# A change to a kernel

A Trainium2 kernel in Tile. Each change is traced through the code before it is run; then its result is given, and at the end why.

## The inputs

From the reference program:

~~~python
D_MODEL = 2048
BATCH = 1
SEQ = 256
DEPTH = 1
D_MIX = D_MODEL
D_SSD = D_MIX // 2
SSD_HEAD_DIM = 64
SSD_HEADS = D_SSD // SSD_HEAD_DIM
SSD_GROUPS = 2
SSD_HEADS_PER_GROUP = SSD_HEADS // SSD_GROUPS
SSD_STATE = 128
SSD_CONV = 5
SSD_CHUNK = 128
SSD_CONV_DIM = D_SSD + 2 * SSD_GROUPS * SSD_STATE
D_POOL = D_MIX - D_SSD
POOL_WINDOWS = (2, 4, 8, 16)
POOL_GROUPS = len(POOL_WINDOWS)
POOL_GROUP_DIM = D_POOL // POOL_GROUPS
D_IN_PROJ = D_SSD + SSD_CONV_DIM + 2 * SSD_HEADS + D_POOL
D_FF = 5632
FFN_CONV = 3
D_PLE = 256
EPS = 1e-6
kernel_name = "hybrid_ssd_pool_convglu_encoder_block"
F32 = jnp.float32
_drawn_inputs = setup_inputs
def setup_inputs(seed: int = 0) -> dict:
    key = jax.random.key(seed)
    ks = jax.random.split(key, 24)
    nrm = lambda k, shape, s: jax.random.normal(k, shape, F32) * s
    gain = lambda k: 1.0 + 0.02 * jax.random.normal(k, (DEPTH, D_MODEL), F32)
    dt0 = jnp.exp(jax.random.uniform(ks[6], (DEPTH, 2, SSD_HEADS), F32,
                                     np.log(1e-3).astype(np.float32), np.log(1e-1).astype(np.float32)))
    dt_bias = dt0 + jnp.log(-jnp.expm1(-dt0))
    return {
        "x": jax.random.normal(ks[0], (BATCH, SEQ, D_MODEL), F32),
        "p": jax.random.normal(ks[1], (DEPTH, BATCH, SEQ, D_PLE), F32),
        "mix_norm_pre": gain(ks[2]),
        "mix_norm_post": gain(ks[3]),
        "w_in": nrm(ks[4], (DEPTH, D_MODEL, D_IN_PROJ), D_MODEL ** -0.5),
        "ssd_conv_w": nrm(ks[5], (DEPTH, SSD_CONV, SSD_CONV_DIM), SSD_CONV ** -0.5),
        "ssd_conv_b": nrm(ks[7], (DEPTH, SSD_CONV_DIM), 0.02),
        "ssd_dt_bias": dt_bias,
        "ssd_a_log": jnp.log(jax.random.uniform(ks[8], (DEPTH, 2, SSD_HEADS), F32, 1.0, 16.0)),
        "ssd_d": 1.0 + 0.1 * jax.random.normal(ks[9], (DEPTH, SSD_HEADS), F32),
        "ssd_norm": 1.0 + 0.02 * jax.random.normal(ks[10], (DEPTH, D_SSD), F32),
        "pool_w": nrm(ks[11], (DEPTH, POOL_GROUPS, POOL_GROUP_DIM, POOL_GROUP_DIM), POOL_GROUP_DIM ** -0.5),
        "pool_scale": 1.0 + 0.1 * jax.random.normal(ks[12], (DEPTH, D_POOL), F32),
        "w_out": nrm(ks[13], (DEPTH, D_MIX, D_MODEL), D_MIX ** -0.5),
        "ffn_norm_pre": gain(ks[14]),
        "ffn_norm_post": gain(ks[15]),
        "w_ffn_up": nrm(ks[16], (DEPTH, D_MODEL, 2 * D_FF), D_MODEL ** -0.5),
        "ffn_conv_w": nrm(ks[17], (DEPTH, FFN_CONV, D_FF), FFN_CONV ** -0.5),
        "ffn_conv_b": nrm(ks[18], (DEPTH, D_FF), 0.02),
        "w_ffn_down": nrm(ks[19], (DEPTH, D_FF, D_MODEL), D_FF ** -0.5),
        "ple_norm_pre": gain(ks[20]),
        "w_ple_gate": nrm(ks[21], (DEPTH, D_MODEL, D_MODEL), D_MODEL ** -0.5),
        "w_ple": nrm(ks[22], (DEPTH, D_PLE, D_MODEL), D_PLE ** -0.5),
        "ple_norm_post": gain(ks[23]),
    }
def setup_inputs(seed=0):
    import zlib
    import numpy as np
    out = dict(_drawn_inputs(seed))
    spreads = {}
    factors = {'mix_norm_pre': 2.885,
     'mix_norm_post': 4.029,
     'ssd_conv_b': 3.502,
     'ssd_norm': 5.457,
     'ffn_norm_pre': 3.78,
     'ffn_norm_post': 18.029,
     'ffn_conv_b': 5.53,
     'ple_norm_pre': 32.761,
     'ple_norm_post': 91.025,
     'ssd_d': 25.444}
    for name, (base, spread) in spreads.items():
        noise = np.random.default_rng([zlib.crc32(name.encode()), seed]).standard_normal(out[name].shape)
        drawn = base * np.exp(spread * noise) if base else spread * noise
        out[name] = __import__('jax').numpy.asarray(drawn.astype(out[name].dtype))
    for name, factor in factors.items():
        out[name] = (out[name] * factor).astype(out[name].dtype)
    return out
~~~

## The kernel

This version passes the check below. Parts that the changes do not touch are left out, as marked.

~~~python
from contextlib import ExitStack, contextmanager, nullcontext
import numpy as np
import concourse.bacc as bacc
import concourse.bass as bass
import concourse.tile as tile
from concourse import mybir
from concourse.bass_utils import run_bass_kernel_spmd
from concourse.masks import make_identity
F32 = mybir.dt.float32
F32R = mybir.dt.float32r
AF = mybir.ActivationFunctionType
ALU = mybir.AluOpType
ORDERED = (mybir.EngineType.Activation, mybir.EngineType.DVE, mybir.EngineType.SP)
P = 128
L = 256
D = 2048
NK = D // P
DSSD = 1024
H = 16
# ... lines 20 to 31 left out
V_MIX, V_SCW, V_SCB, V_SN, V_PS, V_FN = 0, 16, 76, 88, 96, 104
V_FCW, V_PN, V_FCB, V_N = 120, 252, 268, 312
def pool_matrix():
    m = np.zeros((len(WINDOWS), L, L), np.float32)
    for gi, k in enumerate(WINDOWS):
        for t in range(L):
            lo, hi = max(t - k // 2, 0), min(t + (k - k // 2), L)
# ... lines 39 to 41 left out
def build(nc, a, out):
    x = a["x"][0]
    w_dtu, w_xbc, w_z, w_out, w_up = a["w_dtu"], a["w_xbc"], a["w_z"], a["w_out_"], a["w_up"]
    w_down, w_gate, w_ple = a["w_down"], a["w_gate"], a["w_ple_"]
    out = out[0]
    with tile.TileContext(nc) as tc, \
            tc.tile_pool(name="const", bufs=1) as cp, \
            tc.tile_pool(name="weights", bufs=1) as wp, \
            tc.tile_pool(name="pages", bufs=1) as gp, \
            tc.tile_pool(name="small", bufs=1) as sp, \
            tc.tile_pool(name="dram", bufs=1, space=bass.MemoryType.DRAM) as dp, \
            ExitStack() as early, \
            tc.tile_pool(name="pmain", bufs=6, space=bass.MemoryType.PSUM) as pm, \
            tc.tile_pool(name="pmisc", bufs=2, space=bass.MemoryType.PSUM) as pc:
        def ins(r):
            return getattr(r, "ins", r)
        def page(name, dtype=F32):
            return gp.tile([P, 2048], dtype, tag="pg", bufs=13, name=name)
        def mid(name, dtype=F32):
            return gp.tile([P, 1024], dtype, tag="mid", bufs=3, name=name)
        def tiny(name, n=2):
            return sp.tile([P, n], F32, tag="tiny", bufs=40, name=name)
        def main(name):
            return [pm.tile([P, 512], F32, tag="main", name=f"{name}_{i}") for i in range(2)]
        def misc(name):
            return pc.tile([P, 512], F32, tag="misc", name=name)
        def mm(o, lhsT, rhs, start, stop):
            last["pe"] = ins(nc.tensor.matmul(o, lhsT, rhs, start=start, stop=stop, skip_group_check=True))
        ep = early.enter_context(tc.tile_pool(name="early", bufs=1))
# ... lines 71 to 74 left out
        r0 = wp.tile([P, 2048], F32, tag="raw", bufs=3, name="dtur0")
# ... lines 76 to 79 left out
        acc, acc2 = [main(f"dtu{t}") for t in range(2)], main("dtu2")
# ... lines 81 to 87 left out
        def load(dst, src, ahead=False):
# ... lines 89 to 100 left out
        def vec(i):
            return xt[0][:, i:i + 1] if i < V_SCW else vt[:, i - V_SCW:i - V_SCW + 1]
        spare, ready = {}, {}
# ... lines 104 to 106 left out
        def split(name, src, nel, cuts=()):
            if name in ready:
                return ready.pop(name)
            if name in spare:
                hi, lo = spare.pop(name)
            else:
                hi, lo = weight_pair(name)
            for c0, c1 in zip((0, *cuts), (*cuts, nel)):
                s = slice(c0, c1)
                if (name, c0) != ("dtu0", 0):
                    last["act"] = ins(nc.scalar.copy(hi[:, s], src[:, s]))
                last["dve"] = ins(nc.vector.tensor_sub(lo[:, s], src[:, s], hi[:, s].bitcast(F32)))
            return hi, lo
        def raw(name, src=None):
            r = wp.tile([P, 2048], F32, tag="raw", bufs=3, name=name)
            if src is not None:
                last["dma"] = load(r, src, not name.startswith(IN_ORDER))
            return r
        class Panel:
            def __init__(self, name, nk=NK):
                self.hi = [page(f"{name}h{i}", F32R) for i in range(0, nk, 8)]
                self.lo = [page(f"{name}l{i}", F32R) for i in range(0, nk, 8)]
            def __call__(self, k):
                s = slice((k % 8) * L, (k % 8 + 1) * L)
                return self.hi[k // 8][:, s], self.lo[k // 8][:, s]
        class Pairs:
            def __init__(self, name):
                self.pages = [page(f"{name}{i}", F32R) for i in range(0, NK, 4)]
# ... lines 135 to 139 left out
        def put(dst, src, scale):
            hi, lo = dst
            return (ins(nc.scalar.activation(hi, src, AF.Identity, scale=scale)),
                    ins(nc.vector.scalar_tensor_tensor(lo, src, scale, hi.bitcast(F32),
                                                       op0=ALU.mult, op1=ALU.subtract)))
        LOW_LAST = (0, 2), (1,)
        IN_ORDER = ('dn1',)
        work = []
        chain = {}
        @contextmanager
        def in_order():
            block = nc.cur_bb.bb.instructions
            seen = {i.name for i in block}
            yield
            for i in block:
                if i.name in seen or i.engine not in ORDERED:
                    continue
                if i.engine in chain:
                    tc.add_manual_dep(i, chain[i.engine].name,
                                      mybir.DependencyInfo(mybir.DependencyClass.NoSync, mybir.DependencyReason.DATA),
                                      reason="in_order")
                chain[i.engine] = i
        def aside():
            for job in (work.pop(0) if work else ()):
                job()
        def columns(acc):
            c = 0
            for o in acc:
                yield o, c
                c += o.shape[-1]
        def block_sums(name, w, c0, k, held):
            pg = []
            def fetch():
                r = page(f"{name}b{c0}_{k}")
                pg.append(r)
                load(r, w[c0 // 1024, k // 2])
            def add():
                add_blocks(pg[0])
                if held:
                    sums_[name, c0, k] = pg[0], True
            def store():
                if not held:
                    t = dp.tile([P, 2048], F32, tag=f"{name}s{c0}_{k}", bufs=1, name=f"{name}s{c0}_{k}")
                    nc.gpsimd.dma_start(t, pg[0])
                    sums_[name, c0, k] = t, False
# ... lines 185 to 204 stand in the diff
                last["dma"] = load(r[:, 512:], w[c0 // 1024, k0 // 2][:, 512:], not name.startswith(IN_ORDER))
                t, held = sums_[stage, c0, k0]
                if not held:
                    t = lp.tile([P, 2048], F32, tag="own", bufs=1, name=f"{name}t") if name == "gt18" else page(f"{name}t")
                    last["dma"] = load(t, sums_[stage, c0, k0][0], not name.startswith((*IN_ORDER, "gt18")))
            else:
                r = t = raw(f"{name}r", w[c0 // 1024, k0 // 2])
                if stage in APART:
                    t = page(f"{name}t")
                    add_blocks(r, t)
            b11 = split(f"{name}a", r[:, 512:1024], 512)
            b2 = split(f"{name}b", r[:, 1024:], 1024)
            if r is t:
                add_blocks(r)
            t42 = split(f"{name}d", t[:, 1024:], 1024)
            t31 = split(f"{name}c", t[:, :1024], 1024)
            for x, (wh, wl), c, o, own in (
                    ("a11", b11, 0, alt[0], True), ("a12", b2, 0, acc[0][0], False), ("a22", t42, 0, acc[1][0], False),
                    ("s4", b2, 512, acc[0][1], False), ("s2", t42, 512, alt[3], True), ("s1", t31, 512, alt[1], True),
                    ("s3", t31, 0, alt[2], True)):
                xh, xl = a_[x]
                for q, (xx, ww) in enumerate(((xh, wh), (xh, wl), (xl, wh))):
                    mm(o, xx, ww[:, c:c + 512], own and start and q == 0, own and stop and q == 2)
        def combine(name, acc, alt, cut):
            m = [mid(f"{name}v{i}") for i in range(2)]
            p1, s16, s165, s167 = (m[i // 2][:, i % 2 * 512:(i % 2 + 1) * 512] for i in range(4))
            add, sub = nc.vector.tensor_add, nc.vector.tensor_sub
            nc.scalar.copy(p1, alt[0])
            sub(s16, p1, alt[3])
            add(acc[0][0], acc[0][0], p1)
            add(s165, alt[1], s16)
            sub(acc[0][1], acc[0][1], s165)
            add(s167, alt[2], s16)
            add(acc[1][0], acc[1][0], s167)
            add(s165, alt[2], s165)
# ... lines 240 to 245 left out
        def token_major(name, w, c0, ks, get, acc, tail=1, fast=(), alt=None, sums=None, at=()):
            group, held, nu = [], [], len(ks) // 2
            for u in range(nu):
                if u in at:
                    at[u]()
                k0 = ks[2 * u]
                if u in fast:
                    if u == fast[0]:
                        alt = alt + [misc(f"{name}s{i}") for i in (2, 3)]
                    seven_products(f"{name}{k0}", name[:2], w, k0, c0, sums(k0), acc, alt, u == fast[0], u == fast[-1])
                    continue
                r = None if f"{name}{k0}_0" in ready else raw(f"{name}r{k0}", w[c0 // 1024, k0 // 2])
                for j in range(2):
                    group.append((k0 + j, *split(f"{name}{k0}_{j}", r and r[:, j * 1024:(j + 1) * 1024], 1024)))
                if fast and fast[0] < u < fast[-1]:
                    with tc.issue_after(last["act"]):
                        get(k0)
                if u < nu - tail or tail == 1:
                    order = [(t, o, g, q) for t in range(2) for o in columns(acc[t]) for g in group for q in range(3)] \
                        if u == nu - 1 or u - 1 in fast[-1:] else \
                        [(t, o, g, q) for g in group for t in range(2) for q in range(3) for o in columns(acc[t])]
                else:
                    order = [(0, o, g, q) for o in columns(acc[0]) for g in group for q in range(3)]
                    held.extend(group)
                    if u == nu - 1:
                        order += [(1, o, g, q) for o in columns(acc[1]) for g in held for q in range(3)]
                for t, (o, c), (k, wh, wl), q in order:
                    xh, xl = (v[:, t * P:(t + 1) * P] for v in get(k))
                    xx, ww = ((xh, wh), (xh, wl), (xl, wh))[q]
                    c = (c + 512 * (k + 1)) % 1024
                    mm(o, xx, ww[:, c:c + o.shape[-1]], k == ks[0] and q == 0, k == ks[-1] and q == 2)
                if u - 1 in fast[-1:]:
                    combine(name, acc, alt, tail > 1)
                group = []
                aside()
            if nu in at:
                at[nu]()
        def feature_pairs(n, part, get, acc):
            wh, wl = part
            for kk in range(4):
                k = 4 * n + kk
                for f in range(2):
                    s = slice(kk * 256 + f * P, kk * 256 + (f + 1) * P)
                    mm(acc[f], wh[:, s], get.both(k), k == 0, False)
                    mm(acc[f][:, L:], wl[:, s], get(k)[0], False, k == NK - 1)
        def total(o, acc):
            for f in range(2):
                nc.scalar.copy(o[:, f * L:(f + 1) * L], acc[f][:, L:])
                nc.vector.tensor_add(o[:, f * L:(f + 1) * L], o[:, f * L:(f + 1) * L], acc[f][:, :L])
        def rms(name, parts, scale, n=1):
            base = EPS
            for i, q in enumerate(parts):
                m = tiny(f"{name}m{i}", n)
                nc.gpsimd.tensor_scalar(m, q, scale, base, op0=ALU.mult, op1=ALU.add)
# ... lines 300 to 303 left out
        def panel_part(name, pan, src, vcol, k0, k1):
            first = None
            for k in range(k0, k1, 2):
                ps = misc(f"{name}t{k}")
                for j in range(2):
                    for t in range(2):
                        nc.tensor.transpose(ps[:, (2 * j + t) * P:(2 * j + t + 1) * P],
                                            src[t][:, (k + j) * P:(k + j + 1) * P], ident)
                for j in range(2):
                    done = put(pan(k + j), ps[:, j * L:(j + 1) * L], vec(vcol + k + j))
                    first = first or done
            return first
        def row_rstd(name, src):
            r = []
            for t in range(2):
                q = tiny(f"{name}q{t}", 1)
                junk = page(f"{name}j{t}")
                nc.scalar.activation(junk, src[t], AF.Square, accum_out=q)
                r.append(rms(f"{name}{t}", [q], 1.0 / D))
            return r
        def along_tokens(name, r):
            rb = sp.tile([P, L], F32, tag="rb", bufs=1, name=name)
            ps = misc(f"{name}p")
            for t in range(2):
                w = mid(f"{name}w{t}")
                nc.vector.tensor_copy(w[:, :P], r[t][:, 0:1].to_broadcast([P, P]))
# ... lines 330 to 347 stand in the diff
                done = put(hn(k), x_part(k), vec(V_MIX + k))
            return done
        spare["dtu0"] = weight_pair("dtu0")
        turned = ins(nc.vector.tensor_copy(spare["dtu0"][0][:, :352], r0[:, :352]))
        with tc.issue_after(turned):
            front = x_panel(0, 1)
        for u in range(0, NK, 2):
            r = [wp.tile([P, 2048], F32, tag="raw", bufs=3, name=f"dtur{u}") if u else r0, page(f"dtur{u + 1}")]
            for j in range(2):
                k = u + j
                if k == 0:
                    last["dma"] = load(r[0][:, 704:1056], w_dtu[0][:, 704:1056])
                    xload(1, 2)
                    x_panel(1, 2)
                    continue
                for c0, c1 in ((0, 704), (704, 1056)) if k == 1 else ((0, 1056),):
                    last["dma"] = load(r[j][:, c0:c1], w_dtu[k][:, c0:c1])
# ... lines 365 to 368 left out
                elif k == 4:
                    load(vt, a["columns"][:, :V_N - V_SCW])
                elif k == 6:
                    load(small, a["columns"][:, V_N - V_SCW:])
            if u:
                x_panel(u, u + 2)
            for j in range(2):
                k = u + j
                with tc.issue_after(front[0]), tc.issue_after(front[1]):
                    wh, wl = split(f"dtu{k}", r[j][:, :1056], 1056, ((352, 704), (704,), (352,))[k] if k < 3 else ())
                if k == 8:
                    half = last["act"], last["dve"]
                def part(t, q, ns=range(3)):
                    xh, xl = (v[:, t * P:(t + 1) * P] for v in hn(k))
                    xx, ww = ((xh, wh), (xh, wl), (xl, wh))[q]
                    for n in ns:
                        o = acc2[t][:, :352] if n == 2 else acc[t][n][:, :352]
                        mm(o, xx, ww[:, n * 352:(n + 1) * 352], k == 0 and q == 0, k == NK - 1 and q == 1)
                for a_ in ([(t, q, (n,)) for n in range(3) for q in (0, 2, 1) for t in range(2)] if k == 0 else
                           [(t, q, (n,)) for qs in LOW_LAST for n in range(3) for q in qs for t in range(2)] if k < 3 else
                           [(t, q) for t in range(2) for q in (0, 2, 1)] if k > NK - 3 else
                           [(t, q) for qs in LOW_LAST for t in range(2) for q in qs]):
                    part(*a_)
        with tc.issue_after(half[0]), tc.issue_after(half[1]):
            xs_ = [page(f"x{t}") for t in range(2)]
# ... lines 394 to 396 left out
            seg_w = page("seg_w", F32R)
            nc.scalar.activation(seg_w[64:], xs_[0][64:], AF.Copy, scale=0.0)
            seg_w = seg_w.rearrange("p (a q s) -> p a q s", a=4, q=4)
            seg_x = page("seg_x", F32R)
            nc.scalar.activation(seg_x[64:], xs_[0][64:], AF.Copy, scale=0.0)
            seg_x = seg_x.rearrange("p (a i l) -> p a i l", a=4, i=4)
            for a_ in range(4):
                nc.scalar.activation(seg_w[:32, a_], four[:32].unsqueeze(2).to_broadcast([32, 4, P]), AF.Copy,
                                     scale=-1.0)
                nc.scalar.copy(seg_x[32:64, a_], among[32:].unsqueeze(2).to_broadcast([32, 4, P]))
            aneg = ep.tile([P, 32], F32, name="aneg")
            nc.scalar.activation(aneg, alog, AF.Exp)
            nc.gpsimd.tensor_scalar(aneg, aneg, -1.0, None, op0=ALU.mult)
            pt = page("pt")[:, :512].rearrange("p (k t) -> p k t", k=2)
# ... lines 411 to 413 left out
            nc.scalar.copy(pth, pt)
            nc.vector.tensor_sub(ptl, pt, pth.bitcast(F32))
        pmat = page("pmat")
        load(pmat, a["pool_matrix"])
        poolw = page("poolw")
        load(poolw, a["pool_w_"])
        dt = ep.tile([P, 2, 32], F32, name="dt")
        ut = page("u")
        for t in range(2):
            nc.vector.scalar_tensor_tensor(dt[:, t, :], acc[t][0][:, :32], rx[t], dtb, op0=ALU.mult, op1=ALU.add)
            nc.scalar.activation(ut[:, t * 1024:t * 1024 + 320], acc[t][0][:, 32:352], AF.Identity, scale=rx[t])
            nc.vector.tensor_scalar(ut[:, t * 1024 + 320:t * 1024 + 672], acc[t][1][:, :352], rx[t], None,
                                    op0=ALU.mult)
            nc.scalar.activation(ut[:, t * 1024 + 672:(t + 1) * 1024], acc2[t][:, :352], AF.Identity, scale=rx[t])
        rxb = along_tokens("rxb", rx)
        dtf = dt.rearrange("p t h -> p (t h)")
        e1, e2, e3 = (ep.tile([P, 64], F32, name=f"sp{i}") for i in range(3))
        nc.vector.tensor_scalar(e1, dtf, -1.0, None, op0=ALU.mult)
        nc.vector.tensor_tensor(e1, e1, dtf, op=ALU.min)
        nc.scalar.activation(e1, e1, AF.Exp)
        nc.vector.tensor_scalar(e2, e1, 2.0, None, op0=ALU.add)
        nc.vector.reciprocal(e2, e2)
        nc.vector.tensor_mul(e1, e1, e2)
        nc.vector.tensor_mul(e2, e1, e1)
        nc.vector.tensor_scalar(e3, e2, 1.0 / 15.0, None, op0=ALU.mult)
        for c in (13, 11, 9, 7, 5, 3):
            nc.vector.scalar_tensor_tensor(e3, e3, 1.0 / c, e2, op0=ALU.add, op1=ALU.mult)
        nc.vector.scalar_tensor_tensor(e3, e3, 1.0, e1, op0=ALU.add, op1=ALU.mult)
        nc.vector.tensor_scalar(e3, e3, 2.0, None, op0=ALU.mult)
        nc.vector.scalar_tensor_tensor(dtf, dtf, 0.0, e3, op0=ALU.max, op1=ALU.add)
        da = ep.tile([P, 2, 32], F32, name="da")
        da4 = ep.tile([P, 2, 2, 4, H], F32, name="da4")
        nc.vector.tensor_tensor(da, dt, aneg.unsqueeze(1).to_broadcast([P, 2, 32]), op=ALU.mult)
        for d in range(2):
            nc.vector.tensor_scalar(da4[:, :, d], da[:, :, d * H:(d + 1) * H].unsqueeze(2).to_broadcast([P, 2, 4, H]),
                                    1.0 - 2.0 * d, None, op0=ALU.mult)
        dec = ep.tile([P, 4, H], F32, name="dec")
        def decays():
# ... lines 452 to 518 stand in the diff
                for d in range(2):
# ... lines 520 to 559 stand in the diff
            return ap_.rearrange("p (h c) -> p h c", h=n)
        def far(t):
            xd[t] = page(f"xd{t}")[:, :1024]
            nc.vector.tensor_tensor(by_head(xd[t]), by_head(xs[:, t * 1024:(t + 1) * 1024]),
                                    dec[:, t, :].unsqueeze(2).to_broadcast([P, H, 64]), op=ALU.mult)
        def skip(t):
            nc.vector.tensor_tensor(by_head(y[:, t * 1024:(t + 1) * 1024]), by_head(xs[:, t * 1024:(t + 1) * 1024]),
                                    dsk.unsqueeze(2).to_broadcast([P, H, 64]), op=ALU.mult)
        def mix(t, g):
            c0 = t * 1024 + g * 512
            s = 1 - t
# ... lines 571 to 629 stand in the diff
            nc.gpsimd.tensor_scalar(rz[t][:, 0:1], rx[t], 0.5, None, op0=ALU.mult)
            nc.gpsimd.tensor_mul(rz[t][:, 1:2], rz[t][:, 0:1], rz[t][:, 0:1])
            nc.gpsimd.tensor_scalar(rz[t][:, 1:2], rz[t][:, 1:2], 2.0 / DSSD, None, op0=ALU.mult)
            zs = zt[:, t * 1024:(t + 1) * 1024]
            ys = y[:, t * 1024:(t + 1) * 1024]
            ss = tiny(f"ss{t}")
            for g in range(2):
                yg = ys[:, g * 512:(g + 1) * 512]
                zg = zs[:, g * 512:(g + 1) * 512]
                nc.scalar.activation(zg, zacc[t][g], AF.Tanh, scale=rz[t][:, 0:1])
                nc.vector.scalar_tensor_tensor(zg, zg, 1.0, zacc[t][g], op0=ALU.add, op1=ALU.mult)
                nc.vector.tensor_mul(yg, yg, zg)
                nc.scalar.activation(zg, yg, AF.Square, accum_out=ss[:, g:g + 1])
            r = rms(f"yn{t}", [ss], rz[t][:, 1:2], n=2)
            nc.gpsimd.tensor_scalar(r, r, rz[t][:, 0:1], None, op0=ALU.mult)
            for g in range(2):
# ... lines 646 to 651 stand in the diff
                for t in range(2):
                    nc.tensor.transpose(ps[:, (2 * j + t) * P:(2 * j + t + 1) * P],
# ... lines 654 to 660 stand in the diff
            return g
        def pair_sums(name, s, o, a11, a21, a12, a22):
            s1, s2, s3, s4 = (s[:, i * P:(i + 1) * P] for i in range(4))
            nc.vector.tensor_sub(s1, a22, a21)
            nc.vector.tensor_sub(s3, a11, a21)
            nc.vector.tensor_add(s2, s1, a11)
            nc.vector.tensor_sub(s4, a12, s2)
            nc.scalar.copy(o[:, :512], s[:, :512])
            nc.vector.tensor_sub(o[:, 512:], s[:, :512], o[:, :512].bitcast(F32))
            return sums_in(o)
        def sums_in(o):
            return {f"s{i + 1}": (o[:, i * P:(i + 1) * P], o[:, 512 + i * P:512 + (i + 1) * P]) for i in range(4)}
        class Sums:
            def __init__(self, name, pan):
                self.name, self.pan, self.pages, self.got = name, pan, [], {}
            def __call__(self, k):
                if k not in self.got:
                    n = len(self.got)
                    if n % 2 == 0:
                        self.pages.append(page(f"{self.name}p{k}", F32R))
                    s = mid(f"{self.name}s{k}")
                    c = slice((k % 8) * L, (k % 8 + 2) * L)
                    v = s[:, 512:]
                    nc.vector.tensor_add(v, self.pan.hi[k // 8][:, c].bitcast(F32), self.pan.lo[k // 8][:, c].bitcast(F32))
# ... lines 685 to 689 left out
        def sublayer(name, w, ks, get, gain, h, vnext, panel=Panel, fast=((), ()), sums=None, at=(), row=None, then=()):
            mg = []
            sq = [[], []]
            for half in range(2):
                alt = main(f"{name}s{half}") if fast[half] and half == 0 else []
                acc = [main(f"{name}a{half}{t}") for t in range(2)]
                if fast[half]:
                    alt += main(f"{name}s{half}") if half else []
                token_major(f"{name}{half}", w, half * 1024, ks[half], get, acc, 1, fast[half], alt, sums, at if half else ())
                mg.append(page(f"{name}m{half}"))
                for t in range(2):
                    for n in range(2):
                        q = tiny(f"{name}q{t}{half}{n}", 1)
                        m = mg[half][:, t * 1024 + n * 512:t * 1024 + (n + 1) * 512]
                        junk = sp.tile([P, 512], F32, tag="junk", bufs=1, name=f"{name}j{t}{half}{n}")
                        c = slice(half * 1024 + n * 512, half * 1024 + (n + 1) * 512)
                        b = acc[t][n]
                        if row:
                            nc.scalar.activation(junk, b, AF.Square, scale=row[t], accum_out=q)
                            nc.vector.scalar_tensor_tensor(m, b, row[t], gain[:, c], op0=ALU.mult, op1=ALU.mult)
# ... lines 710 to 712 left out
                        sq[t].append(q)
            r = [rms(f"{name}{t}", sq[t], 1.0 / D) for t in range(2)]
            pan = panel(f"{name}x")
            for c in range(4):
                s = slice(c * 512, (c + 1) * 512)
# ... lines 718 to 735 left out
        lp = early.enter_context(tc.tile_pool(name="late", bufs=1))
# ... lines 737 to 743 left out
        def norms_row():
            rb = sp.tile([P, L], F32, tag="rb", bufs=1, name="rfb")
            ps = misc("rfbp")
# ... lines 747 to 759 left out
        for t in range(2):
            h_kept.append(dp.tile([P, D], F32, tag=f"h{t}", bufs=1, name=f"h_kept{t}"))
# ... lines 762 to 772 left out
        for i, w_ in enumerate(which[2:] + which[:2]):
            fetch, add, store = block_sums(*w_, i >= len(which) - 2)
# ... lines 775 to 792 left out
        def own_place(k):
            n = OWN.index(k)
            if n < 3:
                if n == 2:
                    return lp.tile([P, 1024], F32R, name=f"hd{k}")
                if n == 0:
                    own_pages.append(lp.tile([P, 2048], F32R, tag="own", bufs=1, name="hd"))
# ... lines 800 to 805 left out
        def hid_sums_jobs(k):
            o = []
            def make():
                o.append(lp.tile([P, 1024], F32R, tag="hs", bufs=2, name=f"he{k}"))
# ... lines 810 to 821 left out
        parts, slab = [], {}
# ... lines 823 to 852 left out
        def value_out(s, i, acc):
            if s % 2 == i == 0:
                hid.append(page(f"hid{s // 2}"))
            c0 = (s % 2) * 1024 + i * 512
# ... lines 857 to 975 left out
        for half in range(2):
# ... lines 977 to 1035 left out
        "w_xbc": tiles(w_in[:, DSSD:c_dt], 8, 256),
# ... lines 1037 to 1078 left out
~~~

## The check

Each version is built for the chip and then run in the instruction-level simulator with its race detector on. The run must end, and the outputs must be finite and agree with the reference within bounds. A version can fail by a data race, a semaphore race, a deadlock, NaN or inf, wrong values, a read of memory that it has not written, or a refusal by the build. The simulator fills memory that was never written with NaN and refuses most reads of bytes that still belong to an earlier tile. Tile gives a tile its slot at its first write; tiles of one tag take their slots in the order in which the code first writes them, while other ready work may be reordered; a deadlock over slots is found when the kernel is built.

## Change 1, to the kernel above

~~~diff
--- before.py
+++ after.py
@@ -185,20 +185,25 @@
             return fetch, add, store
         early_raw = {}
         def early_fetch(c, k):
-            early_raw[c, k] = page(f"wob{c}_{k}")
+            early_raw[c, k] = page(f"wob{c}_{k}") if c else ep.tile([P, 2048], F32, tag="wob", bufs=1, name=f"wob{c}_{k}")
             load(early_raw[c, k], w_out[c, k // 2])
         def early_add(c, k):
             r = early_raw.pop((c, k))
-            add_blocks(r)
+            yield from block_adds(r)
             t = dp.tile([P, 2048], F32, tag=f"wos{c}_{k}", bufs=1, name=f"wos{c}_{k}")
             nc.gpsimd.dma_start(t, r)
             sums_["wo", c * 1024, k] = t, False
         APART = ("dn",)
-        def add_blocks(r, t=None):
+        def block_adds(r, t=None):
             v = r.rearrange("p (b c) -> p b c", b=4)
             s = v if t is None else t.rearrange("p (b c) -> p b c", b=4)
-            for i, a, b in ((1, v, 0), (0, v, 3), (3, s, 1), (2, s, 3)):
+            for n, (i, a, b) in enumerate(((1, v, 0), (0, v, 3), (3, s, 1), (2, s, 3))):
                 nc.vector.tensor_add(s[:, i], v[:, i], a[:, b])
+                if n == 1:
+                    yield
+        def add_blocks(r, t=None):
+            for _ in block_adds(r, t):
+                pass
         def seven_products(name, stage, w, k0, c0, a_, acc, alt, start, stop):
             if (stage, c0, k0) in sums_:
                 r = raw(f"{name}r")
@@ -330,18 +335,6 @@
                 mm(ps[:, t * P:(t + 1) * P], w[:, :P], ident, True, True)
             nc.vector.tensor_copy(rb, ps[:, :L])
             return rb
-        def conv(o, sc, taps, wcol, wstep, bcol):
-            half = taps // 2
-            for f in range(2):
-                o_, i = (v[:, f * L:(f + 1) * L] for v in (o, sc))
-                nc.scalar.activation(o_, i, AF.Identity, bias=vec(bcol + f), scale=vec(wcol + half * wstep + f))
-                for j in range(taps):
-                    d = j - half
-                    if d == 0:
-                        continue
-                    lo, hi = max(0, -d), L - max(0, d)
-                    nc.vector.scalar_tensor_tensor(o_[:, lo:hi], i[:, lo + d:hi + d], vec(wcol + j * wstep + f),
-                                                   o_[:, lo:hi], op0=ALU.mult, op1=ALU.add)
         hn = Pairs("hn")
         def x_panel(k0, k1):
             for k in range(k0, k1):
@@ -452,67 +445,93 @@
             dps = misc("dps")
             for i, (m, t, d) in enumerate(((2, 0, 0), (3, 1, 1), (0, 1, 0), (1, 0, 1))):
                 mm(dps[:, i * H:(i + 1) * H], mask[:, m, :], da[:, t, d * H:(d + 1) * H], True, True)
+            yield
             nc.scalar.activation(dec.rearrange("p a h -> p (a h)"), dps[:, :64], AF.Exp)
             for d in range(2):
                 nc.gpsimd.tensor_mul(dec[:, d, :], dec[:, d, :], dt[:, d, d * H:(d + 1) * H])
-        ee = [page(f"E{t}") for t in range(2)]
         def seg_sums():
             cps = misc("cps")
             for a_ in range(4):
                 mm(cps[:64, a_ * P:(a_ + 1) * P], da4[:, a_ // 2, a_ % 2].rearrange("p r h -> p (r h)"),
                    mask[:, 3 * (a_ % 2), :], True, True)
+            yield
             hi, c = page("seg_h", F32R)[:64, :512], page("seg_c")[:64, :512]
             nc.scalar.copy(hi, cps[:64, :])
+            yield
             nc.vector.scalar_tensor_tensor(c, hi.bitcast(F32), low, cps[:64, :], op0=ALU.mult, op1=ALU.add)
+            yield
             c4 = c.rearrange("p (a l) -> p a l", a=4)
             for i in range(4):
                 nc.scalar.activation(seg_x[:32, :, i, :], c4[:32], AF.Copy, scale=among[:32, i:i + 1])
+            yield
             for i in range(4):
                 nc.scalar.activation(seg_w[32:64, :, i, :], c4[32:], AF.Copy, scale=four[32:, i:i + 1])
+        ee = {}
         def seg(i):
             t, q = divmod(i, 4)
-            ps = [misc(f"seg{i}{d}") for d in range(2)]
+            if q == 0:
+                ee[t] = page(f"E{t}")
+            ps = main(f"seg{i}")
             for d in range(2):
                 mm(ps[d], seg_w[:, 2 * t + d, q], seg_x[:, 2 * t + d].rearrange("p i l -> p (i l)"), True, True)
+            yield
             e = ee[t][:, q * 512:(q + 1) * 512]
             nc.scalar.copy(e, ps[0])
+            yield
             nc.vector.tensor_tensor(e, ps[1], e, op=ALU.min)
+            yield
             nc.scalar.activation(e, e, AF.Exp)
         cat = Panel.__new__(Panel)
-        cat.hi, cat.lo = [None, page("cath1", F32R)], [None, page("catl1", F32R)]
-        mixh, mixl = page("mixh", F32R), page("mixl", F32R)
-        pw = {}
+        cat.hi, cat.lo = [None, None], [None, None]
+        mixes, pw = [], {}
         def pool_mix(g):
+            if g == 0:
+                mixes.extend((page("mixh", F32R), page("mixl", F32R)))
+            mixh, mixl = mixes
             ps = misc(f"mx{g}")
             for c in range(2):
                 for s, (t0, t1) in enumerate(((0, P + 8), (P - 8, L))):
                     mm(ps[:, c * L + t0:c * L + t1],
                        ut[:, s * 1024 + g * 256 + c * P:s * 1024 + g * 256 + (c + 1) * P],
                        pmat[:, (2 * g + s) * L + t0:(2 * g + s) * L + t1], s == 0, s == 1)
+            yield
             c = slice(g * 512, (g + 1) * 512)
             nc.scalar.copy(mixh[:, c], ps)
+            yield
             nc.vector.tensor_sub(mixl[:, c], ps, mixh[:, c].bitcast(F32))
         def pool_map(g):
-            ps = misc(f"pw{g}")
+            if g == 0:
+                cat.hi[1], cat.lo[1] = page("cath1", F32R), page("catl1", F32R)
             o, w = mid(f"pwp{g}", F32R), poolw[:, g * 512:(g + 1) * 512]
             pw[g] = o[:, :512], o[:, 512:]
             nc.scalar.copy(pw[g][0], w)
+            yield
             nc.vector.tensor_sub(pw[g][1], w, pw[g][0].bitcast(F32))
+            yield
+            ps = misc(f"pw{g}")
             for d in range(2):
                 for c in range(2):
                     wh, wl = (v[:, c * 256 + d * P:c * 256 + (d + 1) * P] for v in pw[g])
-                    xh, xl = (v[:, (2 * g + c) * L:(2 * g + c + 1) * L] for v in (mixh, mixl))
+                    xh, xl = (v[:, (2 * g + c) * L:(2 * g + c + 1) * L] for v in mixes)
                     for q, (ww, xx) in enumerate(((wh, xh), (wh, xl), (wl, xh))):
                         mm(ps[:, d * L:(d + 1) * L], ww, xx, d == 0 and c == 0 and q == 0, c == 1 and q == 2)
-            for d in range(2):
-                put(cat(8 + 2 * g + d), ps[:, d * L:(d + 1) * L], vec(V_PS + 2 * g + d))
+            yield
+            parts = [(cat(8 + 2 * g + d), ps[:, d * L:(d + 1) * L], vec(V_PS + 2 * g + d)) for d in range(2)]
+            for (hi, lo), o, v in parts:
+                nc.scalar.activation(hi, o, AF.Identity, scale=v)
+            yield
+            for (hi, lo), o, v in parts:
+                nc.vector.scalar_tensor_tensor(lo, o, v, hi.bitcast(F32), op0=ALU.mult, op1=ALU.subtract)
         cbm = page("cbm")[:, :1536].rearrange("p (m g s l) -> p m g s l", m=3, g=2, s=2)
         xs = page("xs")
-        def cb(cv, g):
+        conved = {}
+        def cb(g):
+            cv = conved[2]
             ps = misc(f"cb{g}")
             for s in range(2):
                 mm(ps[:, s * L:(s + 1) * L], cv[:, g * L + s * P:g * L + (s + 1) * P],
                    cv[:, (2 + g) * L:(3 + g) * L], True, True)
+            yield
             for s in range(2):
                 dg = ps[:, s * L + s * P:s * L + (s + 1) * P]
                 og = ps[:, s * L + (1 - s) * P:s * L + (2 - s) * P]
@@ -520,40 +539,60 @@
                     nc.vector.scalar_tensor_tensor(cbm[:, d, g, s, :], dg, 0.25, mask[:, d, :],
                                                    op0=ALU.mult, op1=ALU.mult)
                 nc.scalar.activation(cbm[:, 2, g, s, :], og, AF.Copy, scale=0.25)
-        def xs_turn(cv, slab):
+        def xs_turn(slab):
+            cv, pss = conved[slab], []
             for t in range(2):
                 ps = misc(f"xt{slab}{t}")
+                pss.append(ps)
                 for f in range(4):
                     nc.tensor.transpose(ps[:, f * P:(f + 1) * P], cv[:, f * L + t * P:f * L + (t + 1) * P], ident)
+            yield
+            for t, ps in enumerate(pss):
                 nc.scalar.activation(xs[:, t * 1024 + slab * 512:t * 1024 + (slab + 1) * 512], ps, AF.Copy, scale=0.5)
-        def xbc(slab):
-            cv = mid(f"cv{slab}")
-            for i in range(2):
-                acc = main(f"xbc{slab}{i}")
-                for u in range(2):
-                    r = raw(f"xb{slab}{i}r{u}", w_xbc[2 * slab + i, u])
-                    for j in range(2):
-                        part = split(f"xb{slab}{i}{u}_{j}", r[:, j * 1024:(j + 1) * 1024], 1024)
-                        feature_pairs(2 * u + j, part, hn, acc)
-                    aside()
-                sc = ep.tile([P, 512], F32, tag="xr", bufs=2, name=f"xr{slab}{i}")
-                total(sc, acc)
-                v = sc.rearrange("p (f t) -> p f t", f=2)
-                nc.vector.tensor_tensor(v, v, rxb.unsqueeze(1).to_broadcast([P, 2, L]), op=ALU.mult)
-                o = cv[:, i * 512:(i + 1) * 512]
-                conv(o, sc, 5, V_SCW + 4 * slab + 2 * i, 12, V_SCB + 4 * slab + 2 * i)
-                nc.scalar.activation(sc, o, AF.Tanh, scale=0.5)
-                nc.vector.scalar_tensor_tensor(o, sc, 1.0, o, op0=ALU.add, op1=ALU.mult)
-            return cv
+        def half_slab_out(slab, i, acc):
+            if i == 0:
+                conved[slab] = mid(f"cv{slab}")
+            sc = ep.tile([P, 512], F32, tag="xr", bufs=2, name=f"xr{slab}{i}")
+            out = conved[slab][:, i * 512:(i + 1) * 512]
+            w0 = V_SCW + 4 * slab + 2 * i
+            for f in range(2):
+                nc.scalar.copy(sc[:, f * L:(f + 1) * L], acc[f][:, L:])
+            yield
+            for f in range(2):
+                s = slice(f * L, (f + 1) * L)
+                nc.vector.tensor_add(sc[:, s], sc[:, s], acc[f][:, :L])
+            v = sc.rearrange("p (f t) -> p f t", f=2)
+            nc.vector.tensor_tensor(v, v, rxb.unsqueeze(1).to_broadcast([P, 2, L]), op=ALU.mult)
+            yield
+            for f in range(2):
+                s = slice(f * L, (f + 1) * L)
+                nc.scalar.activation(out[:, s], sc[:, s], AF.Identity, bias=vec(V_SCB + 4 * slab + 2 * i + f),
+                                     scale=vec(w0 + 24 + f))
+            yield
+            for f in range(2):
+                o, x_ = (v[:, f * L:(f + 1) * L] for v in (out, sc))
+                for j in (0, 1, 3, 4):
+                    d = j - 2
+                    lo, hi = max(0, -d), L - max(0, d)
+                    nc.vector.scalar_tensor_tensor(o[:, lo:hi], x_[:, lo + d:hi + d], vec(w0 + 12 * j + f),
+                                                   o[:, lo:hi], op0=ALU.mult, op1=ALU.add)
+                yield
+            nc.scalar.activation(sc, out, AF.Tanh, scale=0.5)
+            yield
+            nc.vector.scalar_tensor_tensor(out, sc, 1.0, out, op0=ALU.add, op1=ALU.mult)
         def weigh(t, g):
             w = mid(f"w{t}{g}")
             for h in range(8):
                 nc.scalar.activation(w[:, h * P:(h + 1) * P], cbm[:, 1, g, t, :], AF.Identity,
                                      scale=dt[:, t, H + 8 * g + h:H + 8 * g + h + 1])
+            yield
             for h in range(8):
                 nc.vector.scalar_tensor_tensor(w[:, h * P:(h + 1) * P], cbm[:, 0, g, t, :],
                                                dt[:, t, 8 * g + h:8 * g + h + 1], w[:, h * P:(h + 1) * P],
                                                op0=ALU.mult, op1=ALU.add)
+                if h == 3:
+                    yield
+            yield
             es = ee[t][:, g * 1024:(g + 1) * 1024]
             nc.vector.tensor_mul(es, es, w)
         def by_head(ap_, n=H):
@@ -571,59 +610,83 @@
             po = misc(f"yo{t}{g}")
             with tc.issue_after(last["pe"]):
                 mm(po, cbm[:, 2, g, s, :], xd[s][:, g * 512:(g + 1) * 512], True, True)
-            tm = mid(f"ym{t}{g}")[:, :512]
-            nc.vector.tensor_tensor(by_head(tm, 8), by_head(po, 8),
-                                    dec[:, 2 + s, 8 * g:8 * g + 8].unsqueeze(2).to_broadcast([P, 8, 64]), op=ALU.mult)
-            nc.vector.tensor_add(y[:, c0:c0 + 512], y[:, c0:c0 + 512], tm)
             pd = misc(f"yd{t}{g}")
             for h in range(8):
                 mm(pd[:, h * 64:(h + 1) * 64], ee[t][:, (8 * g + h) * P:(8 * g + h + 1) * P],
                    xs[:, c0 + h * 64:c0 + (h + 1) * 64], True, True)
+            yield
+            tm = mid(f"ym{t}{g}")[:, :512]
+            nc.vector.tensor_tensor(by_head(tm, 8), by_head(po, 8),
+                                    dec[:, 2 + s, 8 * g:8 * g + 8].unsqueeze(2).to_broadcast([P, 8, 64]), op=ALU.mult)
             nc.vector.tensor_add(y[:, c0:c0 + 512], y[:, c0:c0 + 512], pd)
-        def job(f, *args):
-            return lambda: f(*args)
+            nc.vector.tensor_add(y[:, c0:c0 + 512], y[:, c0:c0 + 512], tm)
         xd = {}
-        work.extend([
-            [],
-            [job(pool_mix, 0), job(pool_mix, 1)],
-            [job(pool_mix, 2), job(pool_mix, 3), job(decays), job(seg_sums)],
-            [],
-        ])
-        work[0].append(job(early_fetch, 0, 0))
-        work[2].append(job(early_add, 0, 0))
-        work[1].append(job(early_fetch, 0, 2))
-        work[3].append(job(early_add, 0, 2))
-        bc = xbc(2)
-        work.extend([
-            [job(seg, 0), job(seg, 1), job(pool_map, 0), job(pool_map, 1)],
-            [job(cb, bc, 0), job(cb, bc, 1), job(seg, 2), job(seg, 3)],
-            [job(seg, 4), job(weigh, 0, 0), job(pool_map, 2)],
-            [job(seg, 5), job(pool_map, 3)],
-        ])
-        xa = xbc(0)
-        work.extend([
-            [job(seg, 6)],
-            [job(seg, 7), job(weigh, 0, 1)],
-            [job(xs_turn, xa, 0)],
-            [],
-        ])
-        xb = xbc(1)
         y = page("y")
-        work.extend([
-            [],
-            [],
-            [job(weigh, 1, 0)],
-            [job(xs_turn, xb, 1), job(weigh, 1, 1)],
-            [job(far, 1), job(skip, 0), job(far, 0), job(skip, 1)],
-            [job(mix, 0, 0)],
-            [job(mix, 0, 1), job(mix, 1, 0)],
-            [job(mix, 1, 1)],
-        ])
-        work[4].append(job(early_fetch, 1, 2))
-        work[6].append(job(early_add, 1, 2))
-        zacc = [main(f"z{t}") for t in range(2)]
-        token_major("z", w_z, 0, list(range(NK)), hn, zacc)
-        assert not work
+        begin = {
+            1: [lambda: pool_mix(0)], 2: [lambda: pool_mix(1)], 4: [lambda: pool_mix(2)], 5: [lambda: pool_mix(3)],
+            6: [seg_sums], 7: [decays], 9: [lambda: early_fetch(0, 0)],
+            11: [lambda: seg(0)], 12: [lambda: seg(1), lambda: cb(0)], 13: [lambda: seg(2), lambda: cb(1)],
+            14: [lambda: weigh(0, 0)], 15: [lambda: seg(3)], 16: [lambda: seg(4)], 17: [lambda: seg(5)],
+            18: [lambda: pool_map(0)], 19: [lambda: seg(6)], 20: [lambda: seg(7), lambda: early_add(0, 0)],
+            21: [lambda: pool_map(1)], 22: [lambda: xs_turn(0)], 23: [lambda: pool_map(2)],
+            24: [lambda: weigh(0, 1), lambda: pool_map(3), lambda: early_fetch(0, 2)],
+            26: [lambda: xs_turn(1), lambda: weigh(1, 0)], 27: [lambda: weigh(1, 1), lambda: far(1), lambda: far(0)],
+            28: [lambda: skip(0), lambda: skip(1), lambda: mix(0, 0)], 29: [lambda: mix(0, 1), lambda: early_add(0, 2)],
+            30: [lambda: mix(1, 0)], 31: [lambda: mix(1, 1), lambda: early_fetch(1, 0)],
+        }
+        going = []
+        def go_on():
+            for g in list(going):
+                if next(g, g) is g:
+                    going.remove(g)
+        def start(n):
+            for f in begin.pop(n, ()):
+                g = f()
+                if hasattr(g, "__next__") and next(g, g) is not g:
+                    going.append(g)
+        pieces = [(f"xb{s}{i}{u}", w_xbc[2 * s + i, u], j) for s in (2, 0, 1) for i in range(2) for u in range(2) for j in range(2)]
+        pieces += [(f"z{2 * u}", w_z[0, u], j) for u in range(NK // 2) for j in range(2)]
+        fetched = {}
+        def next_piece():
+            if not pieces:
+                return
+            name, src, j = pieces.pop(0)
+            if j == 0:
+                fetched["raw"] = raw(f"{name}r", src)
+            ready[f"{name}_{j}"] = split(f"{name}_{j}", fetched["raw"][:, j * 1024:(j + 1) * 1024], 1024)
+        def z_step(n):
+            go_on()
+            next_piece()
+            go_on()
+            next_piece()
+            start(n)
+        zacc = []
+        with in_order():
+            for _ in range(5):
+                next_piece()
+            for n in range(24):
+                slab, i, q = (2, 0, 1)[n // 8], n // 4 % 2, n % 4
+                if q == 0:
+                    acc = main(f"xbc{slab}{i}")
+                feature_pairs(q, ready.pop(f"xb{slab}{i}{q // 2}_{q % 2}"), hn, acc)
+                if q == 3:
+                    done = half_slab_out(slab, i, acc)
+                    next(done)
+                    go_on()
+                    next(done)
+                    next_piece()
+                    next(done)
+                    going.append(done)
+                else:
+                    go_on()
+                    next_piece()
+                start(n)
+            work.extend([lambda n=n: z_step(n)] for n in range(24, 32))
+            zacc.extend(main(f"z{t}") for t in range(2))
+            token_major("z", w_z, 0, list(range(NK)), hn, zacc)
+            while going:
+                go_on()
+        assert not (work or pieces or begin or ready)
         zt = page("zt")
         rz = [tiny(f"rz{t}", 3) for t in range(2)]
         for t in range(2):
@@ -646,6 +709,8 @@
                 yg = ys[:, g * 512:(g + 1) * 512]
                 nc.vector.tensor_scalar(yg, yg, r[:, g:g + 1], None, op0=ALU.mult)
         cat.hi[0], cat.lo[0] = page("cath0", F32R), page("catl0", F32R)
+        def job(f, *args):
+            return lambda: f(*args)
         def y_turn(k):
             ps = misc(f"yt{k}")
             for j in range(2):
@@ -654,7 +719,7 @@
                                         y[:, t * 1024 + (k + j) * P:t * 1024 + (k + j + 1) * P], ident)
             for j in range(2):
                 put(cat(k + j), ps[:, j * L:(j + 1) * L], vec(V_SN + k + j))
-        work.extend([[], [job(y_turn, 0)], [job(y_turn, 2), job(y_turn, 4)], [job(y_turn, 6)]])
+        work.extend([[lambda: list(early_add(1, 0))], [job(y_turn, 0)], [job(y_turn, 2), job(y_turn, 4)], [job(y_turn, 6)]])
         def gload(name, src):
             g = cp.tile([P, D], F32, tag="gain", name=name)
             load(g, src.partition_broadcast(P))
~~~

### Trace

1. Hunks in order.
 - `early_fetch`: for c = 0 the block goes to a new `ep` tag "wob" (bufs=1, 8 KiB per partition); for c = 1 it stays a page.
 - `early_add`, `block_adds`: generators with a yield after two of the four adds; `add_blocks` drains the generator.
 - `conv` removed; its arithmetic moves into `half_slab_out`.
 - `decays`, `seg_sums`, `seg`, `pool_mix`, `pool_map`, `cb`, `xs_turn`, `weigh`, `mix` become generators. `seg` moves from "misc" to "main" PSUM. Pages E0/E1, mixh/mixl, cath1/catl1 are created lazily.
 - Driver: `begin`, `going`, `next_piece`, `z_step`, all under `in_order()`, which chains ACT, DVE and SP in code order.
 - The third early block becomes (1, 0) instead of (1, 2); its add becomes the first job of the next work list. `job` moves down.

2. Pieces. There are 3·2·2·2 = 24 xb pieces and 16 z pieces, 40 in all. Five are split first and one per n follows, so piece n exists before `feature_pairs` at n: five at n=0, 28 before n=23's own call, 29 after it. Unit u of z needs indices 24+2u and 25+2u. u=0 needs 25 of 0..28; after `z_step(24)` 31 exist and u=2 needs index 29; after `z_step(30)` all 40 exist. The key `f"z{2 * u}"` plus `_{j}` equals token_major's `f"{name}{k0}_{j}"`, so `split` pops it and never touches the `None` source. Eight work entries meet eight `aside()` calls, so n=24..31 all run and the assert on `begin` holds. The number of weight_pair buffers is left out. If it is five or fewer, a split waits for a matmul of a nearby step, so that matmul's PSUM slots must not wait for later ACT or DVE work; step 3 tests this.

3. Main banks, six slots. n=11: seg0 starts after xbc00 is read by the second `next(done)`. n=12: xbc01, seg0, seg1 fill six. n=13: `go_on` emits seg0's min before seg2's matmuls. n=17: seg3's min precedes seg5. n=20: xbc11, seg6, seg7 make six, seg5 having had its min at n=19. seg7's min is at n=22 and xbc11's add at n=23, before zacc's first matmul. Every release stands earlier in the code than the write needing it.

4. Misc banks, two slots, with tiles held across yields. Could a third tile be needed before a held one is read, on chained engines? n=1..5: pm0 is subtracted at n=3, pm1 at n=4, pm2 at n=6, pm3 at n=7, so at most two are held. cps at n=6 follows pm2's sub; dps at n=7 follows pm3's. n=22: pw0's low part is emitted before `xs_turn(0)` takes both slots. n=23: pool_map(1) comes before xs_turn in `going`, so pw1's matmuls are written before the ACT copies that free xt00. PE is not in `ORDERED`, and pw1's first chained reader comes in `z_step(24)`, after those copies; the copies need only earlier transposes. No cycle forms there.

5. Steps from 24 on call `go_on` twice. z24: pw1 high, pool_map(2) sub; then pw1 low, pool_map(2) matmuls. z25 does the same for pw2 and pw3. z26 emits pw3's low part before xt10 and xt11. z27 reads those; z28 begins yo00 and yd00, both read in z29 before mix(0,1). Two slots suffice.

6. Mid, three slots. cv2 is written from n=3 and last read by cb(1) at n=13; cv0 from n=11 to n=22; w00 from 14 to 17. n=19: cv0, pwp0, cv1 fill it. pwp0's matmuls are at n=20, pwp1 starts at 21; pwp1's matmuls are at n=23, pwp2 starts afterwards in the same step. At n=24 w01 and pwp3 start beside cv1: is pwp2 a fourth? The second `go_on` of z24 has already emitted pwp2's matmuls, so three remain. z27 holds w10 and w11 with cv1 freed at z26.

7. hn takes 4; then seg_w, seg_x, poolw, mixh, mixl give 9, plus seg_h at n=7 and seg_c at n=8: 11, since pmat and u are last read at n=5. At n=17: hn, seg_w, seg_x, poolw, mixh, mixl, E0, cbm, E1 = 12; cath1 at 21 fits, and catl1 at 22 takes a slot freed by seg7's matmuls of n=20. xs at 23 makes 13 with seg_w and seg_x gone. By z27 poolw, mixh, mixl and two hn pages are free: 8 plus xd1 and xd0, then y = 11 at z28. The page wob1_0 at n=31 follows mix(0,1)'s matmuls, which end E0 and xd1, so it fits.

8. Values and order. cv2's last multiply is emitted at n=11, before cb at 12. cv0's is at 19, before 22; cv1's at z25, before z26. seg0 and seg1 end with Exp at 14 and 15; weigh(0,0) multiplies at 17. w10's multiply (z28) and w11's (z29) precede mix(1,0) and mix(1,1). xs_turn(1) copies at z27 before far and skip. `skip` writes y before mix adds. The taps (0,1,3,4), the centre `w0 + 24` and the step 12 equal the old conv; mix swaps two additions, a rounding difference only. mix(1,1) is finished by the `while going` loop.

9. xr, two slots: xr20 ends at n=7's `go_on`, while xr21 fills the second; xr00 at n=11 follows. wob: 0_0 is loaded at 9, added at 20 and 21, stored; 0_2's SP load at z24 waits on that store, which depends on nothing later. The store is on gpsimd, outside the chain.

10. Does (1, 0) instead of (1, 2) break a reader? `if (stage, c0, k0) in sums_` selects the stored sum, and the else branch computes it with `add_blocks(r)`; either gives the same values. `list(early_add(1, 0))` drains the generator, so the store is really issued.

11. Operands: each new DVE instruction has at most one PSUM input (`acc[f][:, :L]` with sc, `ps[1]` with e). The gpsimd work in decays stays in SBUF. Tile supplies the waits for the bank accesses; NoSync edges only fix order and agree with code order.

12. Two items cannot be read: other callers of `conv`, and the total size of `ep`. The 8 KiB gain is partly answered by the later `lp` pool, which already prints at least 20 KiB in tags own, hd and hs, though whether it shares the space is left out.

13. Nothing found fails. The riskiest new access is pw1's bank at n=23, requested while xt00 and xt01 are held; it closes because `nc.scalar.activation(xs[...], ps, AF.Copy, scale=0.5)` precedes every chained reader of pw1. The forecast is a pass, with unseen space and unseen `conv` callers as the remaining risk.

Verdict before the run: it passes the check (chance of passing: 82 in 100).

### Result

The version passed the check.

## Why change 1 passed

A near version deadlocked:

~~~text
DeadlockException: Deadlock detected!
Tile pwp2_1363 (needed by I-1364, InstTensorCopy from kernel.py::507) is waiting for a slot of tag 'mid' of pool 'pages' (bufs=3); all of that tag's slots are held by cv0_985, cv1_1271, w01_1354.
Tile xt01_1407 (needed by I-1408, InstMatmult from kernel.py::548) is waiting for a slot of tag 'misc' of pool 'pmisc' (bufs=2); all of that tag's slots are held by pw1_1329, xt00_1402.
Tile z1_0_1496 (needed by I-1504, InstMatmult from kernel.py::69) is waiting for a slot of tag 'main' of pool 'pmain' (bufs=6); all of that tag's slots are held by seg7_0_1350, seg7_1_1351, xbc11_0_1307, xbc11_1_1308, z0_0_1494, z0_1_1495.
[cut]
~~~

From that version to this one (the hunks that bear on the fault; one other is left out):

~~~diff
--- before.py
+++ after.py
@@ -624,19 +624,14 @@
         y = page("y")
         begin = {
-            0: [lambda: early_fetch(0, 0)],
-            1: [lambda: pool_mix(0)],
-            2: [lambda: pool_mix(1)],
-            4: [lambda: pool_mix(2)],
-            5: [lambda: pool_mix(3), lambda: early_add(0, 0)],
-            6: [decays],
-            7: [seg_sums],
-            11: [lambda: seg(0)], 12: [lambda: cb(0), lambda: cb(1)], 13: [lambda: seg(1)], 15: [lambda: seg(2)],
-            14: [lambda: weigh(0, 0)],
-            16: [lambda: seg(4)], 17: [lambda: seg(3), lambda: pool_map(0)], 18: [lambda: seg(5), lambda: pool_map(1)],
-            19: [lambda: seg(6)], 20: [lambda: seg(7), lambda: weigh(0, 1), lambda: pool_map(2)], 21: [lambda: xs_turn(0)],
-            22: [lambda: pool_map(3), lambda: early_fetch(0, 2)],
-            24: [lambda: weigh(1, 0)], 25: [lambda: weigh(1, 1), lambda: early_add(0, 2)], 26: [lambda: xs_turn(1)],
-            27: [lambda: far(1), lambda: far(0)], 28: [lambda: skip(0), lambda: skip(1), lambda: mix(0, 0)],
-            29: [lambda: mix(0, 1)], 30: [lambda: mix(1, 0)], 31: [lambda: mix(1, 1), lambda: early_fetch(1, 0)],
+            1: [lambda: pool_mix(0)], 2: [lambda: pool_mix(1)], 4: [lambda: pool_mix(2)], 5: [lambda: pool_mix(3)],
+            6: [seg_sums], 7: [decays], 9: [lambda: early_fetch(0, 0)],
+            11: [lambda: seg(0)], 12: [lambda: seg(1), lambda: cb(0)], 13: [lambda: seg(2), lambda: cb(1)],
+            14: [lambda: weigh(0, 0)], 15: [lambda: seg(3)], 16: [lambda: seg(4)], 17: [lambda: seg(5)],
+            18: [lambda: pool_map(0)], 19: [lambda: seg(6)], 20: [lambda: seg(7), lambda: early_add(0, 0)],
+            21: [lambda: pool_map(1)], 22: [lambda: xs_turn(0)], 23: [lambda: pool_map(2)],
+            24: [lambda: weigh(0, 1), lambda: pool_map(3), lambda: early_fetch(0, 2)],
+            26: [lambda: xs_turn(1), lambda: weigh(1, 0)], 27: [lambda: weigh(1, 1), lambda: far(1), lambda: far(0)],
+            28: [lambda: skip(0), lambda: skip(1), lambda: mix(0, 0)], 29: [lambda: mix(0, 1), lambda: early_add(0, 2)],
+            30: [lambda: mix(1, 0)], 31: [lambda: mix(1, 1), lambda: early_fetch(1, 0)],
         }
         going = []
~~~

The weak point is the "mid" tag, which has three slots (`bufs=3`). The deciding rules are stated with the case: a slot is given at first write, in code order. The code adds that `in_order()` chains ACT, DVE and SP.

In the near version `weigh(0, 1)` and `pool_map(2)` start at n=20 and `xs_turn(0)` only at 21. The first write of `pwp2` is `nc.scalar.copy(pw[g][0], w)`, and it waits while `cv0`, `cv1` and `w01` hold the slots. `cv0` is freed by the transposes of `xs_turn(0)`. `xt01` waits for a "misc" slot held by `pw1` and `xt00`. The first reader of `pw1` is an ACT instruction of n=21, chained behind the stuck copy. The copy of `xt00` also stands behind it, so the cycle closes. The `z1_0` line is likely a consequence.

This version keeps it right with `22: [lambda: xs_turn(0)], 23: [lambda: pool_map(2)]` and `weigh(0, 1)` at 24. Both turns of `cv0` stand in the code before the copy into `pwp2`. They take "misc" after the last read of `pw0`, in n=22's `go_on`. The matmuls of `pw1` come at n=23, when the next "misc" readers on ACT are the `xs` copies.

On a chip. No chip run of this version is shown, and a pass in the simulator leaves that open.

The trace in hindsight. Step 6 decided it: n=19 holds `cv0`, `pwp0`, `cv1`; `cv0` ends at n=22; the matmuls of `pwp1` precede `pwp2` at n=23; those of `pwp2` come in `z_step(24)` before `w01` and `pwp3`. Steps 4 and 5 close the "misc" half of the same cycle. Step 3 closes "main".



The open points of step 2 (number of weight pairs) and step 12 (callers of `conv`, size of `ep`) rested on left-out lines; the pass settles them for this build.

To carry over. When jobs are rescheduled under a forced engine order, list for each tag the tiles alive at every first write, and check that whatever frees a slot does not need an instruction chained behind that write, through another pool's slots as well.
